# A change to a kernel

A Trainium2 kernel in Tile for eight cores. Each change is traced through the code before it is run; then its result is given, and at the end why.

## The inputs

From the reference program:

~~~python
D_MODEL = 1024
BATCH = 1
SEQ = 256
DEPTH = 2
HEAD_DIM = 64
H_A = 4
H_B = 4
H_C = 8
D_MIX = (H_A + H_B + H_C) * HEAD_DIM
IDX_HEADS = 8
IDX_DIM = 64
TOPK_MAX = 256
DILATIONS = ((128, 1), (512, 4), (2048, 16))
Q_BLOCK = 128
D_FF = 2816
N_MOD = 9
IN_COLS = 3 * D_MIX + IDX_HEADS * IDX_DIM + IDX_DIM + IDX_HEADS
EPS = 1e-6
kernel_name = 'hybrid_dsa_stickbreak_dilated_macaron_adaln'
_drawn_inputs = setup_float32
def setup_float32(seed: int = 0) -> dict:
    key = jax.random.key(0)
    ks = jax.random.split(key, 24)
    f32 = jnp.float32
    L, D = DEPTH, D_MODEL
    def nrm(k, shape, scale):
        return jax.random.normal(k, shape, f32) * scale
    def gain(k, shape):
        return 1.0 + 0.05 * jax.random.normal(k, shape, f32)
    return {
        'x': nrm(ks[0], (BATCH, SEQ, D), 1.0),
        'c': nrm(ks[1], (BATCH, D), 1.0),
        'w_ada': nrm(ks[2], (L, D, N_MOD * D), 0.5 * D ** -0.5),
        'b_ada': nrm(ks[3], (L, N_MOD * D), 0.02),
        'norm_ffn1': gain(ks[4], (L, D)),
        'w_gate1': nrm(ks[5], (L, D, D_FF), D ** -0.5),
        'w_up1': nrm(ks[6], (L, D, D_FF), D ** -0.5),
        'w_down1': nrm(ks[7], (L, D_FF, D), D_FF ** -0.5),
        'norm_mix': gain(ks[8], (L, D)),
        'w_in': nrm(ks[9], (L, D, IN_COLS), D ** -0.5),
        'qn_a': gain(ks[10], (L, HEAD_DIM)),
        'kn_a': gain(ks[11], (L, HEAD_DIM)),
        'qn_c': gain(ks[12], (L, HEAD_DIM)),
        'kn_c': gain(ks[13], (L, HEAD_DIM)),
        'g_out': gain(ks[14], (L, D_MIX)),
        'w_out': nrm(ks[15], (L, D_MIX, D), D_MIX ** -0.5),
        'norm_ffn2': gain(ks[16], (L, D)),
        'w_gate2': nrm(ks[17], (L, D, D_FF), D ** -0.5),
        'w_up2': nrm(ks[18], (L, D, D_FF), D ** -0.5),
        'w_down2': nrm(ks[19], (L, D_FF, D), D_FF ** -0.5),
    }
def setup_float32(seed=0):
    import zlib
    import numpy as np
    out = dict(_drawn_inputs(seed))
    spreads = {}
    factors = {'norm_ffn1': 3.479,
     'qn_a': 6.543,
     'kn_a': 7.548,
     'qn_c': 5.5,
     'kn_c': 6.939,
     'norm_ffn2': 4.286}
    for name, (base, spread) in spreads.items():
        noise = np.random.default_rng([zlib.crc32(name.encode()), seed]).standard_normal(out[name].shape)
        drawn = base * np.exp(spread * noise) if base else spread * noise
        out[name] = jnp.asarray(drawn.astype(out[name].dtype))
    for name, factor in factors.items():
        out[name] = (out[name] * factor).astype(out[name].dtype)
    return out
def setup_inputs():
    return {k: jnp.asarray(v).astype(jnp.bfloat16) for k, v in setup_float32(0).items()}
~~~

## The kernel

This version passes the check below. Parts that the changes do not touch are left out, as marked.

~~~python
import contextlib
import numpy as np
import concourse.bass as bass
from concourse import mybir
BF = mybir.dt.bfloat16
H16 = mybir.dt.float16
F32 = mybir.dt.float32
I32 = mybir.dt.int32
ALU = mybir.AluOpType
ACT = mybir.ActivationFunctionType
AX = mybir.AxisListType
GROUPS = [list(range(8))]
# ... lines 13 to 78 left out
def _body(tc, ins, out):
    nc = tc.nc
    cn = {k: nc.inline_tensor(v, name="c_" + k) for k, v in _consts().items()}
    with contextlib.ExitStack() as es:
# ... lines 83 to 85 left out
        def mm_tile(shape, dt=F32, name="mm"):
            return ps.tile(shape, dt, name=name, tag="mm", bufs=6)
        def sm_tile(shape, dt=F32, name="sm"):
            return ps.tile(shape, dt, name=name, tag="sm", bufs=2)
        def tmp(shape, dt, name, bufs=1):
            return rot.tile(shape, dt, name=name, tag=name, bufs=bufs)
        def mm(*a, **k):
            return nc.tensor.matmul(*a, **k)
# ... lines 94 to 96 left out
        def start(dst, src, after=None):
            i = nc.sync.dma_start(out=dst, in_=src)
            if after is not None:
                tc.add_manual_dep(i.ins, after.ins.name, SYNC, reason="gate")
            if len(chain) >= DEPTH:
                tc.add_manual_dep(i.ins, chain[-DEPTH].ins.name, SYNC, reason="pace")
# ... lines 103 to 105 left out
        def issue(n=None, after=None):
            n = len(todo) if n is None else n
            for dst, src in todo[:n]:
                start(dst, src, after)
            del todo[:n]
        rows = pool.tile([64, 128], BF, name="rows")
        nc.vector.memset(rows[:], 0.0)
        ada = {0: pool.tile([128, 9216], BF, name="ada0"), 1: None}
        def load_ada(l, m0, m1):
            dma(ada[l][:, m0 * 1024:m1 * 1024], ins["w_ada"][l][:, m0 * 1024:m1 * 1024])
# ... lines 116 to 119 left out
        crow = pool.tile([1, 128], BF, name="crow")
        nc.sync.dma_start(out=crow[:], in_=ins["c"][:, :])
        scr = pool.tile([128, 1], F32, name="scr")
        scr2 = pool.tile([128, 1], F32, name="scr2")
        nc.vector.memset(scr[:], 0.0)
        one = pool.tile([1, 1], BF, name="one")
        nc.vector.memset(one[:], 1.0)
# ... lines 127 to 154 stand in the diff
                t = pool.tile([128, 8, 352], BF, name=f"{n}{l}{i}", tag=n, bufs=2)
                s = ins[f"{nm}{i}"][l].rearrange("(j p) f -> p j f", p=128)
                for a in range(2):
                    dma(t[:, 4 * a:4 * a + 4], s[:, 4 * a:4 * a + 4])
                r.append(t)
            return r
        def load_down(l, i):
            d = pool.tile([128, 3, 1024], BF, name=f"wd{l}{i}", tag="wd", bufs=2)
            for b in range(2):
                dma(d[:, b, :], ins[f"w_down{i}"][l][b * 128:b * 128 + 128, :])
            dma(d[0:96, 2, :], ins[f"w_down{i}"][l][256:352, :])
            return d
        def alloc_in(l):
            return (pool.tile([128, 8, 648], BF, name=f"wi{l}"), pool.tile([128, 8, 512], BF, name=f"wh{l}"))
        def load_in(l, part):
            w = ins["w_in"][l]
            ti, th = win[l]
            if part == 0:
                s = w[:, 768:1352].rearrange("(j p) f -> p j f", p=128)
                for a in range(4):
                    dma(ti[:, 2 * a:2 * a + 2, 0:512], s[:, 2 * a:2 * a + 2, 0:512])
            else:
                dma(ti[:, :, 576:648], w[:, 1280:1352].rearrange("(j p) f -> p j f", p=128))
                dma(ti[:, :, 512:576], w[:, bass.ds(hd * 64 + 1608, 64)].rearrange("(j p) f -> p j f", p=128))
                for dst, off, idx in ((0, 0, hd), (64, 2120, pid), (128, 256, hd), (192, 2632, pid),
                                      (256, 512, hd), (320, 1864, hd), (384, 3144, pid), (448, 1352, hd)):
                    dma(th[:, :, dst:dst + 64], w[:, bass.ds(idx * 64 + off, 64)].rearrange("(j p) f -> p j f", p=128))
        def load_out(l):
            t = pool.tile([128, 12, 128], BF, name=f"wo{l}")
            dma(t[0:64, 0:8], ins["w_out"][l][512:1024, :].rearrange("(k p) f -> p k f", p=64))
            dma(t[64:128, 0:8], ins["w_out"][l][0:512, :].rearrange("(k p) f -> p k f", p=64))
            dma(t[0:64, 8:12], ins["w_out"][l][0:256, :].rearrange("(k p) f -> p k f", p=64))
# ... lines 187 to 201 stand in the diff
        gsc = pool.tile([128, 3], F32, name="gsc")
        nc.vector.memset(gsc[:], 0.5)
        nc.vector.memset(gsc[:, 1:2], 1.0)
        wz = pool.tile([128, 512], H16, name="wz")
        nc.vector.memset(wz[:], 0.0)
        def warm(n):
            t = mm_tile([128, 512], name="warm")
            for i in range(n):
                mm(t[:], lhsT=ident16[:], rhs=wz[:], start=True, stop=True)
# ... lines 211 to 215 left out
        def gather(dst, src, stream):
            exchange(dst, src, stream, repeat="R p f -> S p R f")
        def a2a(dst, src, stream):
            exchange(dst, src, stream, rearrange="R p S f -> S p R f")
        md = {l: pool.tile([128, 9], F32, name=f"md{l}") for l in range(2)}
        gain = {l: pool.tile([128, 3], F32, name=f"gain{l}") for l in range(2)}
        gates = {l: pool.tile([128, 3], F32, name=f"gate{l}") for l in range(2)}
        def mods_send(l, ms, name):
            nm = len(ms)
            p = sm_tile([128, nm, 8], name="pm" + name)
            for i, m in enumerate(ms):
                for b in range(8):
                    mm(p[:, i, b:b + 1], lhsT=ada[l][:, m * 1024 + b * 128:m * 1024 + b * 128 + 128], rhs=cond[:], start=True, stop=True)
            ms_ = pool.tile([128, 8, nm], F32, name="ms" + name)
            nc.scalar.copy(ms_[:], p[:].rearrange("p m b -> p b m"))
            mr = pool.tile([128, 8, nm], F32, name="mr" + name)
            a2a(mr[:], ms_[:], "M")
            return mr
        def mods_recv(l, mr, nm, name, spans):
            red = pool.tile([128, nm], F32, name="red" + name)
            first = nc.vector.tensor_reduce(out=red[:], in_=mr[:].rearrange("p r m -> p m r"), axis=AX.X, op=ALU.add)
            o = 0
            for a, b in spans:
                nc.vector.tensor_add(md[l][:, a:b], red[:, o:o + b - a], colt[:, l * 9 + a:l * 9 + b])
                o += b - a
            return first
        def gain_cols(l, s0, s1):
            nc.vector.scalar_tensor_tensor(out=gain[l][:, s0:s1], in0=md[l][:, 3 * s0 + 1:3 * s1 - 1:3], scalar=1.0,
# ... lines 244 to 250 stand in the diff
        xT = [pool.tile([128, 128], F32, name=f"xT{h}") for h in range(2)]
        xp = sm_tile([128, 256], BF, name="xp")
        for h in range(2):
            nc.tensor.transpose(xp[:, h * 128:(h + 1) * 128], x0[:, h, :], identb[:])
# ... lines 255 to 273 stand in the diff
            st = sm_tile([128, 1], name="st")
# ... lines 275 to 285 stand in the diff
            rb = [None, None]
            def r_first(h):
                ms = tmp([128, 1], F32, "msf", 2)
                nc.vector.tensor_reduce(out=ms[:], in_=rcv[:, h, :, 130:132].bitcast(F32).rearrange("p k c -> p c k"), axis=AX.X, op=ALU.add)
                rc = tmp([128, 1], F32, "rcf", 2)
# ... lines 291 to 301 stand in the diff
                if rc is not None:
                    rp = sm_tile([128, 128], name="rp")
                    mm(rp[:], lhsT=rc[:].to_broadcast([128, 128]), rhs=identf[:], start=True, stop=True)
                    rb[h] = tmp([128, 128], F32, "rbf", 2)
                    nc.scalar.copy(rb[h][:], rp[:])
                bc = tmp([128, 2], F32, "bcol", 3)
                nc.vector.tensor_copy(bc[0:n, :], p[0:n, :, 128])
                t1 = tmp([128, 2, 128], F32, "t1", 3)
                nc.vector.tensor_mul(t1[0:n, 0, :], p[0:n, 0, 0:128], rb[h][0:n, :])
                sg = tmp([128, 128], F32, "sg", 3)
                nc.scalar.activation(sg[0:n, :], t1[0:n, 0, :], ACT.Silu, bias=bc[0:n, 0:1])
                nc.vector.tensor_mul(t1[0:n, 1, :], p[0:n, 1, 0:128], rb[h][0:n, :])
                flush()
                def fin_():
                    nc.vector.scalar_tensor_tensor(out=hid[h][0:n, b, :], in0=t1[0:n, 1, :], scalar=bc[0:n, 1:2],
                                                   in1=sg[0:n, :], op0=ALU.add, op1=ALU.mult)
                pend.append(fin_)
                return first
# ... lines 320 to 335 left out
            def finish(h, rs):
                if nxt is None:
                    def last():
                        po = mm_tile([128, 128], name="po")
                        mm(po[:], lhsT=xT[h][:], rhs=identf[:], start=True, stop=False)
                        for k in range(8):
                            mm(po[:], lhsT=rs[:, k, :], rhs=dgate[:], start=False, stop=(k == 7))
                        xo = tmp([128, 128], BF, "xo", 2)
                        nc.vector.tensor_copy(xo[:], po[:])
                        gather(fin[:, h], xo[:], "AB"[h])
                        nc.sync.dma_start(out=out[0, h * 128:(h + 1) * 128, :], in_=fin[:, h].rearrange("p r f -> p (r f)"))
                    return last, lambda: None
                nl, ns, nr = nxt
                box = []
                def a():
                    acc = mm_tile([128, 128], name="acc")
                    for k in range(8):
                        mm(acc[:], lhsT=ident16[:], rhs=rs[:, k, :], start=(k == 0), stop=(k == 7))
                    residual(acc[:], l, s, h)
                    box.append(x_first(nl, ns, h))
                def b():
                    x_send(box[0], h, nr)
                return a, b
# ... lines 359 to 370 stand in the diff
            post = hook() if hook else None
            block(1, 1)
# ... lines 373 to 387 stand in the diff
                if i == 0 or n < 128:
                    k = sum(x[2] == n for x in blocks)
                    nc.scalar.copy(bc[0:n, i:i + k], pb[0:n, i:i + k])
            bd = tmp([128, nb, 128], H16, "bd" + name)
# ... lines 392 to 411 stand in the diff
            hs = (slice(0, 128), slice(128, 256))
            def own(j):
                return rm[:, bass.ds(hf, 1), j, 0:128].rearrange("p o t -> p (o t)")
            def stats(h):
                ms[h] = tmp([128, 1], F32, "ms", 2)
                nc.vector.tensor_reduce(out=ms[h][:], in_=rm[:, h, :, 130:132].bitcast(F32).rearrange("p k c -> p c k"), axis=AX.X, op=ALU.add)
                rc[h] = tmp([128, 1], F32, "rc", 2)
                nc.gpsimd.tensor_tensor(out=rc[h][:], in0=ms[h][:], in1=phalf[:, 0:1], op=ALU.pow)
                e2[h] = tmp([128, 1], F32, "e2", 2)
                nc.vector.tensor_scalar(out=e2[h][:], in0=ms[h][:], scalar1=EPS, scalar2=None, op0=ALU.mult)
                rinv[h] = tmp([128, 1], F32, "rinv", 2)
                nc.vector.tensor_mul(rinv[h][:], ms[h][:], rc[h][:])
            def spread(h):
                rp = sm_tile([128, 256], name="rp2")
                mm(rp[:, 128:256], lhsT=rinv[h][:].to_broadcast([128, 128]), rhs=identf[:], start=True, stop=False, skip_group_check=True)
                mm(rp[:, 0:128], lhsT=rc[h][:].to_broadcast([128, 128]), rhs=identf[:], start=False, stop=True, skip_group_check=True)
                nc.scalar.copy(rib[:, hs[h]], rp[:, 128:256])
# ... lines 429 to 435 stand in the diff
                        mm(pqk[:, q, hs[h]], lhsT=th[:, j, q * 128:q * 128 + 128], rhs=rm[:, h, j, 0:128],
                           start=(h == 0 and q == 0 and j == 0), stop=False, skip_group_check=True)
            def proj_v(h):
                for j in range(8):
                    mm(pv[:, h, :], lhsT=rm[:, h, j, 0:128], rhs=th[:, j, 256:448], start=(h == 0 and j == 0), stop=False, skip_group_check=True)
            def rank1(dst, lhsT, rhs):
                mm(dst, lhsT=lhsT, rhs=rhs, start=False, stop=True, skip_group_check=True)
            KK = tmp([128, 256], H16, "KK")
            ki2 = tmp([128, 256], H16, "ki2")
            QK = tmp([128, 2, 256], H16, "QK")
# ... lines 446 to 453 stand in the diff
                sqk = tmp([128, 2, 128], F32, "sqk", 2)
                nc.scalar.activation(sqk[:], pqk[:, :, hs[h]], ACT.Square)
                return sqk
            def norm1(h, sqk):
                pn = sm_tile([128, 4], name="pn")
                for q in range(2):
                    mm(pn[:, 2 * q:2 * q + 2], lhsT=sqk[:, q, :], rhs=blk[:], start=True, stop=True)
                nv = tmp([128, 4], F32, "nv", 2)
                nc.vector.tensor_scalar(out=nv[:], in0=pn[:], scalar1=1.0 / 64, scalar2=e2[h][:], op0=ALU.mult, op1=ALU.add)
                nr = tmp([128, 4], F32, "nr", 2)
                nc.gpsimd.tensor_tensor(out=nr[:], in0=nv[:], in1=phalf[:, 0:4], op=ALU.pow)
                return nr
            def norm2(h, nr):
                nk2 = tmp([128, 4, 64], F32, "nk2", 2)
                nc.scalar.copy(nk2[:], nr[:].unsqueeze(2).to_broadcast([128, 4, 64]))
                pnb = sm_tile([128, 2, 128], name="pnb")
                for q in range(2):
                    mm(pnb[:, q, :], lhsT=nk2[:, 2 * q:2 * q + 2, :].rearrange("p a b -> p (a b)"), rhs=identf[:], start=True, stop=True)
                nb = tmp([128, 2, 128], F32, "nb", 2)
                if h == 0:
                    nc.scalar.mul(nb[:, 0, :], pnb[:, 0, :], gam[:, l:l + 1])
                    nc.scalar.copy(nb[:, 1, :], pnb[:, 1, :])
                else:
# ... lines 477 to 507 stand in the diff
                for j in range(8):
                    mm(pqi[b // 2][:, b % 2, :], lhsT=ti[:, j, b * 128:b * 128 + 128], rhs=own(j), start=(b % 2 == 0 and j == 0), stop=False, skip_group_check=True)
            def bias_qi(b):
# ... lines 511 to 545 stand in the diff
                for g in range(2):
                    for q in range(2):
                        ksrc = (ki2 if q == 0 else KK)[64 * q:64 * q + 64, :]
# ... lines 549 to 556 stand in the diff
            nc.vector.tensor_add(S[:], psc[:], idxmask[:])
            qbr = tmp([128, 128], F32, "qbr")
            nc.scalar.copy(qbr[0:64, :], pqb[0:64, :])
            qb = tmp([128, 128], H16, "qb")
            nc.gpsimd.tensor_tensor(out=qb[0:64, :], in0=qbr[0:64, :], in1=rbq[0:64, bass.ds(hf * 128, 128)], op=ALU.mult)
            def topk():
# ... lines 563 to 569 left out
                        nc.vector.match_replace(out=nwk[:], in_to_replace=m8[:], in_values=wk[:], imm_value=-3.0e38)
                        wk = nwk
                        yield None
            tk = topk()
            def step(n):
                r = None
# ... lines 576 to 582 stand in the diff
            pz = mm_tile([128, 256], name="pz")
            mm(pz[:], lhsT=ident16[:], rhs=maskb[:], start=True, stop=False)
            mm(pz[:], lhsT=qb[0:64, :], rhs=KK[0:64, ::-1], start=False, stop=True)
            tz = tmp([128, 256], F32, "tz")
            nc.scalar.activation(tz[:], pz[:], ACT.Tanh, scale=1.0 / 16)
            uu = tmp([128, 256], F32, "uu")
            nc.gpsimd.tensor_scalar(out=uu[:], in0=tz[:], scalar1=-0.5, scalar2=0.5, op0=ALU.mult, op1=ALU.add)
# ... lines 590 to 592 left out
            rank1(pv[:, 1, :], rib[0:1, hs[1]], br[:, 0:192])
            raw = tmp([128, 2, 128], F32, "raw")
            nc.scalar.mul(raw[:, 0, :], pqk[:, 0, hs[1]], gam[:, l:l + 1])
            nc.scalar.copy(raw[:, 1, :], pqk[:, 1, hs[1]])
# ... lines 597 to 599 left out
            nc.vector.tensor_tensor_scan(out=pp[:, 1:257], data0=uu[:], data1=uu[:], initial=1.0, op0=ALU.mult, op1=ALU.bypass)
            ab = tmp([128, 256], H16, "ab")
# ... lines 602 to 612 left out
            pay = tmp([128, 264], H16, "payo")
# ... lines 614 to 691 left out
            poaq = sm_tile([128, 64], name="poaq")
            for b in range(2):
                mm(poaq[:], lhsT=pta[b][:], rhs=V[:, b, 0:64], start=(b == 0), stop=(b == 1))
            poa = mm_tile([128, 64], name="poa")
# ... lines 696 to 698 left out
            pay2 = tmp([128, 68], H16, "pay2")
            nc.scalar.activation(sqo[:], poaq[:], ACT.Square, scale=rls[:, 3:4], accum_out=sto[:, 3:4])
            nc.vector.scalar_tensor_tensor(out=pay2[:, 0:64], in0=poa[:], scalar=gcol[:, 2 + l:3 + l], in1=rlbs[:], op0=ALU.mult, op1=ALU.mult)
            nc.vector.scalar_tensor_tensor(out=pay2[:, 64:68].bitcast(F32), in0=sto[:, 3:4].to_broadcast([128, 2]), scalar=EPS / 4,
                                           in1=hmask[:], op0=ALU.add, op1=ALU.mult)
            od = pool.tile([128, 8, 68], H16, name=f"od{l}", tag="od")
            gather(od[:].bitcast(I32), pay2[:].bitcast(I32), "B")
            table(ACT.Silu)
            if post:
                post()
            warm(4)
            so = tmp([128, 6], F32, "so")
            ro = tmp([128, 6], F32, "ro")
# ... lines 712 to 766 stand in the diff
        fin = pool.tile([128, 2, 8, 128], BF, name="fin")
        nop = (lambda: None, lambda: None)
        gcol = pool.tile([128, 4], F32, name="gcol")
        gam = pool.tile([128, 2], F32, name="gam")
        for dst, off, idx in ((0, 512, pid), (64, 256, hd)):
            nc.scalar.dma_start(out=rows[32:34, dst:dst + 64], in_=ins["g_out"][:, bass.ds(idx * 64 + off, 64)])
        for dst in (0, 64):
            nc.scalar.dma_start(out=rows[34:36, dst:dst + 64], in_=ins["g_out"][:, bass.ds(hd * 64, 64)])
        for i, n in enumerate(("qn_a", "qn_c", "kn_a", "kn_c")):
# ... lines 776 to 782 stand in the diff
                nc.vector.tensor_copy(gcol[:], rt2[:, 0:4])
# ... lines 784 to 790 stand in the diff
        def hook0b():
            mrd = mods_send(0, [5, 6, 7, 8], "d")
            def post():
                mods_recv(0, mrd, 4, "d", ((5, 9),))
                gain_cols(0, 2, 3)
                gate_cols(0, 1, 3)
            return post
        mrc = []
        def hook1a():
# ... lines 800 to 811 stand in the diff
                maskb = load_const("maskb", [128, 256], cn["maskb"][bass.ds(hf, 1)].rearrange("o p f -> (o p) f"), H16)
                biasc = load_const("biasc", [128, 2, 384], cn["biasc"][bass.ds(pid, 1)].rearrange("o p s f -> (o p) s f"), H16)
                biasa = load_const("biasa", [128, 2, 256], cn["biasa"][bass.ds(pid, 1)].rearrange("o p s f -> (o p) s f"), H16)
                load_ada(0, 5, 7)
                load_ada(0, 7, 9)
                wo[0] = load_out(0)
                gu[0, 2] = load_gu(0, 2)
                wd[0, 2] = load_down(0, 2)
                ada[1] = pool.tile([128, 9216], BF, name="ada1")
                for m in range(0, 9, 2):
                    load_ada(1, m, min(m + 2, 9))
                n1 = len(todo)
                gu[1, 1] = load_gu(1, 1)
                wd[1, 1] = load_down(1, 1)
                win[1] = alloc_in(1)
                load_in(1, 1)
                load_in(1, 0)
                wo[1] = load_out(1)
            else:
                gu[1, 2] = load_gu(1, 2)
# ... lines 832 to 841 stand in the diff
~~~

## The check

Each version is built for the chip and then run in the instruction-level simulator with its race detector on. The run must end, and the outputs must be finite and agree with the reference within bounds. A version can fail by a data race, a semaphore race, a deadlock, NaN or inf, wrong values, a read of memory that it has not written, or a refusal by the build. The simulator fills memory that was never written with NaN and refuses most reads of bytes that still belong to an earlier tile. Tile gives a tile its slot at its first write; tiles of one tag take their slots in the order in which the code first writes them, while other ready work may be reordered; a deadlock over slots is found when the kernel is built.

## Change 1, to the kernel above

~~~diff
--- before.py
+++ after.py
@@ -127,28 +127,25 @@
         def table(fn):
             nc.scalar.activation(scr2[:], scr[:], fn)
         table(ACT.Silu)
-        for m in (0, 1, 3):
+        for m in (0, 1):
             load_ada(0, m, m + 1)
         issue()
-        pid = nc.partition_id()
-        hf = pid % 2
-        hd = pid // 2
+        for i, n in enumerate(("norm_ffn1", "norm_mix", "norm_ffn2")):
+            nc.scalar.dma_start(out=rows[18 + 2 * i:20 + 2 * i, :], in_=ins[n][:, :])
+        ident16 = pool.tile([128, 128], H16, name="ident16")
+        identb = pool.tile([128, 128], BF, name="identb")
         identf = pool.tile([128, 128], F32, name="identf")
-        nc.scalar.dma_start(out=identf[:], in_=cn["identf"][:, :])
+        nc.sync.dma_start(out=ident16[:], in_=cn["ident16"][:, :])
         x0 = pool.tile([128, 2, 128], BF, name="x0")
         dma(x0[:], ins["x"][0].rearrange("(h p) f -> p h f", p=128))
         bada = ins["b_ada"].rearrange("l (m c) -> (l m) c", c=1024)
-        nc.scalar.dma_start(out=rows[0:18, :], in_=bada[:, bass.ds(pid * 128, 128)])
+        pidp = nc.gpsimd.partition_id()
+        nc.gpsimd.dma_start(out=rows[0:18, :], in_=bada[:, bass.ds(pidp * 128, 128)])
         pc_ = sm_tile([128, 1], name="pcond")
         mm(pc_[:], lhsT=crow[:], rhs=one[:], start=True, stop=True)
         cond = pool.tile([128, 1], H16, name="cond")
         nc.scalar.activation(cond[:], pc_[:], ACT.Silu)
-        for i, n in enumerate(("norm_ffn1", "norm_mix", "norm_ffn2")):
-            nc.scalar.dma_start(out=rows[18 + 2 * i:20 + 2 * i, :], in_=ins[n][:, :])
-        ident16 = pool.tile([128, 128], H16, name="ident16")
-        identb = pool.tile([128, 128], BF, name="identb")
-        nc.vector.tensor_copy(identb[:], identf[:])
-        nc.vector.tensor_copy(ident16[:], identf[:])
+        nc.vector.tensor_copy(identb[:], ident16[:])
         def load_gu(l, i):
             r = []
             for n, nm in (("wg", "w_gate"), ("wu", "w_up")):
@@ -187,15 +184,17 @@
             return t
         gu, wd, win, wo = {}, {}, {}, {}
         gu[0, 1] = load_gu(0, 1)
-        issue()
+        issue(3)
+        pid = nc.partition_id()
+        hf = pid % 2
+        hd = pid // 2
         wd[0, 1] = load_down(0, 1)
-        load_ada(0, 2, 3)
-        load_ada(0, 4, 5)
+        load_ada(0, 2, 5)
         win[0] = alloc_in(0)
         load_in(0, 1)
         load_in(0, 0)
         blk = load_const("blk", [128, 2], cn["blk"][:, :], F32)
-        cst = pool.tile([128, 1], F32, name="cst")
+        cst = pool.tile([128, 1], BF, name="cst")
         nc.vector.memset(cst[:], 1.0 / 1024)
         phalf = pool.tile([128, 8], F32, name="phalf")
         nc.vector.memset(phalf[:], -0.5)
@@ -244,7 +243,7 @@
                                            in1=colt[:, 18 + 2 * s0 + l:17 + 2 * s1 + l:2], op0=ALU.add, op1=ALU.mult)
         def gate_cols(l, s0, s1):
             nc.vector.tensor_mul(gates[l][:, s0:s1], md[l][:, 3 * s0 + 2:3 * s1:3], gsc[:, s0:s1])
-        mra = mods_send(0, [0, 1, 3], "a")
+        mra = mods_send(0, [0, 1], "a")
         PW = 132
         def col_pay():
             return tmp([128, PW], H16, "pay", 4)
@@ -255,19 +254,21 @@
         rt = sm_tile([128, 32], BF, name="rt")
         nc.tensor.transpose(rt[:], rows[0:32, :], identb[0:32, 0:32])
         colt = pool.tile([128, 32], F32, name="colt")
+        sq0 = []
         for h in range(2):
             nc.vector.tensor_copy(xT[h][:], xp[:, h * 128:(h + 1) * 128])
+            sq0.append(tmp([128, 128], BF, "sq", 2))
+            nc.scalar.activation(sq0[h][:], xT[h][:], ACT.Square)
         nc.vector.tensor_copy(colt[:], rt[:])
+        nc.vector.tensor_copy(identf[:], ident16[:])
         pay0 = [col_pay() for _ in range(2)]
         def x_first(l, s, h):
             pay = col_pay()
-            sq = tmp([128, 128], F32, "sq", 2)
+            sq = tmp([128, 128], BF, "sq", 2)
             nc.scalar.activation(sq[:], xT[h][:], ACT.Square)
             nc.vector.tensor_scalar(out=pay[:, 0:128], in0=xT[h][:], scalar1=gain[l][:, s:s + 1], scalar2=None, op0=ALU.mult)
-            if s == 0:
-                nc.vector.tensor_copy(pay[:, 128:130], md[l][:, 0:4:3])
-            else:
-                nc.vector.tensor_copy(pay[:, 128:130], md[l][:, 3 * s:3 * s + 1].to_broadcast([128, 2]))
+            if s != 1:
+                nc.vector.tensor_copy(pay[:, 128:129], md[l][:, 3 * s:3 * s + 1])
             return pay, sq
         def x_send(ctx, h, rcv):
             pay, sq = ctx
@@ -275,11 +276,17 @@
             mm(st[:], lhsT=sq[:], rhs=cst[:], start=True, stop=True)
             nc.vector.tensor_scalar(out=pay[:, 130:132].bitcast(F32), in0=st[:], scalar1=EPS / 8, scalar2=None, op0=ALU.add)
             gather(rcv[:, h].bitcast(I32), pay[:].bitcast(I32), "AB"[h])
+        sh = {}
+        def shift_cols(l):
+            p = pool.tile([128, 2], H16, name=f"shp{l}")
+            nc.vector.tensor_copy(p[:], md[l][:, 3:4].to_broadcast([128, 2]))
+            sh[l] = pool.tile([128, 8, 2], H16, name=f"sh{l}")
+            gather(sh[l][:].bitcast(I32), p[:].bitcast(I32), "M")
         def new_rcv(l, s):
             return pool.tile([128, 2, 8, PW], H16, name=f"rcv{l}{s}", tag=f"rcv{s}")
         def residual(p, l, s, h):
             nc.vector.scalar_tensor_tensor(out=xT[h][:], in0=p, scalar=gates[l][:, s:s + 1], in1=xT[h][:], op0=ALU.mult, op1=ALU.add)
-        def ffn(l, i, s, rcv, nxt, prev, loads=(0, 0), hook=None):
+        def ffn(l, i, s, rcv, nxt, prev, loads=(0, 0), hook=None, pre=None):
             wg, wu = gu[l, i]
             d = wd[l, i]
             hid = [tmp([128, 3, 128], H16, "hid", 2) for _ in range(2)]
@@ -291,11 +298,13 @@
                 nc.gpsimd.tensor_tensor(out=rc[:], in0=ms[:], in1=phalf[:, 0:1], op=ALU.pow)
                 return rc
             pend = []
-            def block(h, b, rc=None):
+            def block(h, b, rc=None, mid=None):
                 o, n = MB[b]
                 p = mm_tile([128, 2, 129], name="pgu")
                 first = None
                 for q, w in enumerate((wg, wu)):
+                    if q and mid:
+                        mid()
                     for j in range(8):
                         x = mm(p[0:n, q, :], lhsT=w[:, j, o:o + n], rhs=rcv[:, h, j, 0:129], start=(j == 0), stop=(j == 7))
                         first = first or x
@@ -359,12 +368,13 @@
             rc = r_first(0)
             issue(loads[0], block(0, 0, rc))
             prev[0]()
-            block(0, 1)
-            prev[1]()
+            block(0, 1, None, prev[1])
             block(0, 2)
             if nxt is None:
                 dgate = tmp([128, 128], H16, "dgate")
                 nc.vector.tensor_scalar(out=dgate[:], in0=ident16[:], scalar1=gates[l][:, s:s + 1], scalar2=None, op0=ALU.mult)
+            if pre:
+                pre[0]()
             fA = finish(0, down(0))
             rc = r_first(1)
             issue(loads[1], block(1, 0, rc))
@@ -373,15 +383,16 @@
             if post:
                 post()
             fA[0]()
-            block(1, 2)
-            fA[1]()
+            block(1, 2, None, fA[1])
+            if pre:
+                pre[1]()
             return finish(1, down(1))
-        def bias_cols(l, rcv, blocks, name):
+        def bias_cols(l, blocks, name):
             nb = len(blocks)
             pb = mm_tile([128, nb], name="pb")
             for i, (w, o, n) in enumerate(blocks):
                 for j in range(8):
-                    mm(pb[0:n, i:i + 1], lhsT=w[:, j, o:o + n], rhs=rcv[:, 0, j, 129:130],
+                    mm(pb[0:n, i:i + 1], lhsT=w[:, j, o:o + n], rhs=sh[l][:, j, 0:1],
                        start=(j == 0 and i == 0), stop=(j == 7), skip_group_check=True)
             bc = tmp([128, nb], F32, "bc" + name)
             for i, (w, o, n) in enumerate(blocks):
@@ -392,20 +403,27 @@
             for i, (w, o, n) in enumerate(blocks):
                 nc.vector.tensor_scalar(out=bd[0:n, i, :], in0=ident16[0:n, :], scalar1=bc[0:n, i:i + 1], scalar2=None, op0=ALU.mult)
             return bd
-        def bias_row(l, rcv, parts):
+        def bias_row(l, parts):
             br = tmp([1, 200], H16, "brow")
             p = mm_tile([1, 200], name="pbr")
             d0 = 0
             for i, (w, o, n) in enumerate(parts):
                 for j in range(8):
-                    mm(p[:, d0:d0 + n], lhsT=rcv[:, 0, j, 129:130], rhs=w[:, j, o:o + n],
+                    mm(p[:, d0:d0 + n], lhsT=sh[l][:, j, 0:1], rhs=w[:, j, o:o + n],
                        start=(j == 0 and i == 0), stop=(j == 7), skip_group_check=True)
                 d0 += n
             nc.scalar.copy(br[:, 0:d0], p[:, 0:d0])
             return br
-        def mix(l, rcv, rm, nxt, prev, loads, loads2, hook, hook2):
+        def bias_kq(l, box):
             ti, th = win[l]
-            ms, rc, rinv, e2, rb = ([None, None] for _ in range(5))
+            box.append(bias_cols(l, ((th, 0, 128), (th, 128, 128), (ti, 512, 128), (th, 448, 64)), "k"))
+        def bias_vi(l, box):
+            ti, th = win[l]
+            box.append(bias_row(l, ((th, 256, 192), (ti, 640, 8))))
+            box.append(bias_cols(l, [(ti, b * 128, 128) for b in range(4)], "i"))
+        def mix(l, rm, nxt, prev, bias, loads, loads2, hook, hook2):
+            ti, th = win[l]
+            ms, rc, rinv, e2, pkk = ([None, None] for _ in range(5))
             rib = tmp([128, 256], H16, "rib")
             rbq = tmp([128, 256], F32, "rbq")
             rib_q = rib[:, bass.ds(hf * 128, 128)]
@@ -429,7 +447,9 @@
                 nc.scalar.copy(rbq[:, hs[h]], rp[:, 0:128])
             def proj_kk(h):
                 for j in range(8):
-                    mm(pkk[:, hs[h]], lhsT=ti[:, j, 512:640], rhs=rm[:, h, j, 0:128], start=(h == 0 and j == 0), stop=False, skip_group_check=True)
+                    x = mm(pkk[h][:], lhsT=ti[:, j, 512:640], rhs=rm[:, h, j, 0:128], start=(j == 0), stop=False)
+                    if h == 1 and j == 0:
+                        issue(loads, x)
             def proj_qk(h, qs=(0, 1)):
                 for q in qs:
                     for j in range(8):
@@ -446,8 +466,8 @@
             Q1, K1 = QK[:, 0, :], QK[:, 1, :]
             V = tmp([128, 2, 192], H16, "V")
             def evac_kk(h):
-                nc.vector.tensor_mul(KK[:, hs[h]], pkk[:, hs[h]], rbq[:, hs[h]])
-                nc.vector.tensor_mul(ki2[0:64, hs[h]], pkk[64:128, hs[h]], rbq[64:128, hs[h]])
+                nc.vector.tensor_mul(KK[:, hs[h]], pkk[h][:], rbq[:, hs[h]])
+                nc.vector.tensor_mul(ki2[0:64, hs[h]], pkk[h][64:128, :], rbq[64:128, hs[h]])
             def evac_v(h):
                 nc.scalar.mul(V[:, h, :], pv[:, h, :], rc[h][:])
             def norm0(h):
@@ -477,31 +497,33 @@
                     nc.scalar.copy(nb[:], pnb[:])
                 return nb
             table(ACT.Exp)
-            bd = bias_cols(l, rcv, ((th, 0, 128), (th, 128, 128), (ti, 512, 128), (th, 448, 64)), "k")
-            br = bias_row(l, rcv, ((th, 256, 192), (ti, 640, 8)))
-            prev[0]()
+            pkk[0] = mm_tile([128, 128], name="pkk")
+            proj_kk(0)
+            stats(0)
             pqk = mm_tile([128, 2, 256], name="pqk")
             proj_qk(0)
-            stats(0)
+            spread(0)
+            prev[0]()
             prev[1]()
-            pkk = mm_tile([128, 256], name="pkk")
-            proj_kk(0)
-            spread(0)
-            bi = bias_cols(l, rcv, [(ti, b * 128, 128) for b in range(4)], "i")
+            if not bias:
+                bias_kq(l, bias)
+                bias_vi(l, bias)
+            bd, br, bi = bias
+            rank1(pkk[0][:], bd[:, 2, :], rib[:, hs[0]])
+            evac_kk(0)
             for q in range(2):
                 rank1(pqk[:, q, hs[0]], bd[:, q, :], rib[:, hs[0]])
-            rank1(pkk[:, hs[0]], bd[:, 2, :], rib[:, hs[0]])
             sqA = norm0(0)
             pv = mm_tile([128, 2, 192], name="pv")
             proj_v(0)
             rank1(pv[:, 0, :], rib[0:1, hs[0]], br[:, 0:192])
             nrA = norm1(0, sqA)
-            evac_kk(0)
             evac_v(0)
-            for j in range(8):
-                x = mm(pkk[:, hs[1]], lhsT=ti[:, j, 512:640], rhs=rm[:, 1, j, 0:128], start=False, stop=False, skip_group_check=True)
-                if j == 0:
-                    issue(loads, x)
+            nbA = norm2(0, nrA)
+            nc.vector.tensor_mul(QK[:, :, hs[0]], pqk[:, :, hs[0]], nbA[:])
+            warm(3)
+            pkk[1] = mm_tile([128, 128], name="pkk")
+            proj_kk(1)
             stats(1)
             pqi = [mm_tile([128, 2, 128], name="pqi") for _ in range(2)]
             def proj_qi(b):
@@ -511,35 +533,29 @@
                 rank1(pqi[b // 2][:, b % 2, :], bi[:, b, :], rib_q)
             proj_qi(0)
             proj_qi(1)
-            spread(1)
             pwi = sm_tile([128, 8], name="pwi")
             for j in range(8):
                 mm(pwi[:], lhsT=own(j), rhs=ti[:, j, 640:648], start=(j == 0), stop=False)
+            spread(1)
             proj_qi(2)
-            mm(pwi[:], lhsT=rib[0:1, bass.ds(hf * 128, 128)], rhs=br[:, 192:200], start=False, stop=True)
-            rank1(pkk[:, hs[1]], bd[:, 2, :], rib[:, hs[1]])
+            rank1(pkk[1][:], bd[:, 2, :], rib[:, hs[1]])
+            evac_kk(1)
             bias_qi(0)
             bias_qi(1)
-            proj_qi(3)
-            bias_qi(2)
-            bias_qi(3)
+            qi = tmp([128, 4, 128], H16, "qi")
+            nc.scalar.copy(qi[:, 0:2], pqi[0][:])
+            mm(pwi[:], lhsT=rib[0:1, bass.ds(hf * 128, 128)], rhs=br[:, 192:200], start=False, stop=True)
             wsel = tmp([128, 8], F32, "wsel")
             nc.vector.tensor_copy(wsel[:], pwi[:])
             wdg = tmp([128, 8, 128], H16, "wdg")
             for h in (5, 7):
                 nc.gpsimd.tensor_scalar(out=wdg[:, h, :], in0=ident16[:], scalar1=wsel[:, h:h + 1], scalar2=None, op0=ALU.mult)
-            evac_kk(1)
-            qi = tmp([128, 4, 128], H16, "qi")
-            nc.scalar.copy(qi[:, 0:2], pqi[0][:])
+            proj_qi(3)
+            bias_qi(2)
+            bias_qi(3)
+            nc.scalar.copy(qi[:, 2:4], pqi[1][:])
             for h in (0, 2, 1, 3, 4, 6):
                 nc.vector.tensor_scalar(out=wdg[:, h, :], in0=ident16[:], scalar1=wsel[:, h:h + 1], scalar2=None, op0=ALU.mult)
-            nc.scalar.copy(qi[:, 2:4], pqi[1][:])
-            nbA = norm2(0, nrA)
-            pqb = sm_tile([128, 128], name="pqb")
-            for j in range(8):
-                mm(pqb[0:64, :], lhsT=th[:, j, 448:512], rhs=own(j), start=(j == 0), stop=False)
-            mm(pqb[0:64, :], lhsT=bd[0:64, 3, 0:64], rhs=rib[0:64, bass.ds(hf * 128, 128)], start=False, stop=True)
-            nc.vector.tensor_mul(QK[:, :, hs[0]], pqk[:, :, hs[0]], nbA[:])
             rl = tmp([128, 8, 256], H16, "rl")
             for gp in range(2):
                 pr = [mm_tile([128, 2, 256], name="pr") for _ in range(2)]
@@ -549,8 +565,11 @@
                         mm(pr[q][:, g, :], lhsT=qi[64 * q:64 * q + 64, 2 * gp + g, :], rhs=ksrc, start=True, stop=True)
                 nc.vector.tensor_scalar(out=rl[:, 4 * gp:4 * gp + 3:2, :], in0=pr[0][:], scalar1=0.0, scalar2=None, op0=ALU.max)
                 nc.scalar.activation(rl[:, 4 * gp + 1:4 * gp + 4:2, :], pr[1][:], ACT.Relu)
-            proj_qk(1, (0,))
-            psc = mm_tile([128, 256], name="psc")
+            pqb = sm_tile([128, 128], name="pqb")
+            for j in range(8):
+                mm(pqb[0:64, :], lhsT=th[:, j, 448:512], rhs=own(j), start=(j == 0), stop=False)
+            mm(pqb[0:64, :], lhsT=bd[0:64, 3, 0:64], rhs=rib[0:64, bass.ds(hf * 128, 128)], start=False, stop=True)
+            psc = sm_tile([128, 256], name="psc")
             for i, h in enumerate((0, 2, 1, 3, 4, 6, 5, 7)):
                 mm(psc[:], lhsT=wdg[:, h, :], rhs=rl[:, h, :], start=(i == 0), stop=(i == 7))
             S = tmp([128, 256], F32, "S")
@@ -576,7 +595,7 @@
                 for _ in range(n):
                     r = next(tk)
                 return r
-            proj_qk(1, (1,))
+            proj_qk(1)
             for q in range(2):
                 rank1(pqk[:, q, hs[1]], bd[:, q, :], rib[:, hs[1]])
             sqB = norm0(1)
@@ -712,55 +731,59 @@
             y3 = [tmp([128, 3, 128], H16, "y3", 2) for _ in range(2)]
             pyc = [mm_tile([128, 128], name="pyc") for _ in range(2)]
             pyb = [mm_tile([128, 128], name="pyb") for _ in range(2)]
+            pya = [mm_tile([128, 128], name="pya") for _ in range(2)]
             nc.vector.tensor_reduce(out=so[:, 0:4], in_=oc[:, :, 256:264].bitcast(F32).rearrange("p k c -> p c k"), axis=AX.X, op=ALU.add)
-            nc.vector.tensor_reduce(out=so[:, 4:6], in_=od[:, :, 64:68].bitcast(F32).rearrange("p k c -> p c k"), axis=AX.X, op=ALU.add)
-            for h in range(2):
-                nc.gpsimd.tensor_tensor(out=ro[:, h:6:2], in0=so[:, h:6:2], in1=phalf[:, 0:3], op=ALU.pow)
-            pyt, xs = [None, None], []
+            nc.gpsimd.tensor_tensor(out=ro[:, 0:4], in0=so[:, 0:4], in1=phalf[:, 0:4], op=ALU.pow)
             def heads_cb(h):
                 for k in range(8):
                     mm(pyc[h][:], lhsT=oc[0:64, k, hs[h]], rhs=wo[l][0:64, k, :], start=(k == 0), stop=(k == 7))
                     if k % 2 == 0:
                         mm(pyb[h][:], lhsT=oc[64:128, k + h, 0:128], rhs=wo[l][64:128, 4 + k // 2, :], start=(k == 0), stop=(k == 6))
             def heads_a(h):
-                pya = [mm_tile([128, 128], name="pya") for _ in range(2)]
                 for kk in range(4):
                     for t in range(2):
                         w = wo[l][0:64, 8 + kk, :] if t == 0 else wo[l][64:128, kk, :]
-                        x = mm(pya[t][64 * t:64 * t + 64, :], lhsT=od[64 * t:64 * t + 64, 2 * kk + h, 0:64], rhs=w, start=(kk == 0), stop=(kk == 3))
+                        x = mm(pya[h][64 * t:64 * t + 64, :], lhsT=od[64 * t:64 * t + 64, 2 * kk + h, 0:64], rhs=w, start=(kk == 0), stop=(kk == 3))
+                return x
+            def scale_cb(h):
                 nc.scalar.mul(y3[h][:, 0, :], pyc[h][:], ro[:, h:h + 1])
                 nc.vector.tensor_scalar(out=y3[h][:, 1, :], in0=pyb[h][:], scalar1=ro[:, 2 + h:3 + h], scalar2=None, op0=ALU.mult)
-                nc.vector.tensor_scalar(out=y3[h][0:64, 2, :], in0=pya[0][0:64, :], scalar1=ro[0:64, 4 + h:5 + h], scalar2=None, op0=ALU.mult)
-                nc.scalar.mul(y3[h][64:128, 2, :], pya[1][64:128, :], ro[64:128, 4 + h:5 + h])
-                return x
-            def join(h):
-                pyt = mm_tile([128, 128], name="pyt")
-                for g in range(3):
-                    mm(pyt[:], lhsT=y3[h][:, g, :], rhs=ident16[:], start=(g == 0), stop=(g == 2))
-                residual(pyt[:], l, 1, h)
+            pyt = [None, None]
+            def join(h, gs):
+                for g in gs:
+                    mm(pyt[h][:], lhsT=y3[h][:, g, :], rhs=ident16[:], start=(g == 0), stop=(g == 2))
             heads_cb(0)
+            heads_cb(1)
+            nc.vector.tensor_reduce(out=so[:, 4:6], in_=od[:, :, 64:68].bitcast(F32).rearrange("p k c -> p c k"), axis=AX.X, op=ALU.add)
+            nc.gpsimd.tensor_tensor(out=ro[:, 4:6], in0=so[:, 4:6], in1=phalf[:, 0:2], op=ALU.pow)
+            for h in range(2):
+                scale_cb(h)
             heads_a(0)
-            heads_cb(1)
-            join(0)
+            x = heads_a(1)
+            issue(loads2, x)
+            for h in range(2):
+                pyt[h] = sm_tile([128, 128], name="pyt")
+                join(h, (0, 1))
+            nc.vector.tensor_scalar(out=y3[0][:, 2, :], in0=pya[0][:], scalar1=ro[:, 4:5], scalar2=None, op0=ALU.mult)
+            nc.scalar.mul(y3[1][:, 2, :], pya[1][:], ro[:, 5:6])
+            join(0, (2,))
+            join(1, (2,))
+            residual(pyt[0][:], l, 1, 0)
             c0 = x_first(nxt[0], nxt[1], 0)
-            issue(loads2, heads_a(1))
+            residual(pyt[1][:], l, 1, 1)
             x_send(c0, 0, nxt[2])
-            join(1)
             c1 = x_first(nxt[0], nxt[1], 1)
             if hook2:
                 hook2()
             x_send(c1, 1, nxt[2])
             warm(2)
-        mods_recv(0, mra, 3, "a", ((0, 2), (3, 4)))
+        x = mods_recv(0, mra, 2, "a", ((0, 2),))
+        issue(2, x)
         gain_cols(0, 0, 1)
         rcv = new_rcv(0, 0)
-        sq0 = []
-        for h in range(2):
-            sq0.append(tmp([128, 128], F32, "sq", 2))
-            nc.scalar.activation(sq0[h][:], xT[h][:], ACT.Square)
         for h in range(2):
             nc.vector.tensor_scalar(out=pay0[h][:, 0:128], in0=xT[h][:], scalar1=gain[0][:, 0:1], scalar2=None, op0=ALU.mult)
-            x = nc.vector.tensor_copy(pay0[h][:, 128:130], md[0][:, 0:4:3])
+            x = nc.vector.tensor_copy(pay0[h][:, 128:129], md[0][:, 0:1])
             x_send((pay0[h], sq0[h]), h, rcv)
         issue(None, x)
         warm(6)
@@ -776,7 +799,7 @@
             c0 = 64 * (i % 2)
             nc.scalar.dma_start(out=rows[36 + 2 * (i // 2):38 + 2 * (i // 2), c0:c0 + 64], in_=ins[n][:, :])
         def hook0():
-            mrb = mods_send(0, [2, 4], "b")
+            mrb = mods_send(0, [2, 3, 4], "b")
             rt2 = sm_tile([128, 32], BF, name="rt2")
             nc.tensor.transpose(rt2[:], rows[32:64, :], identb[32:64, 32:64])
             def post():
@@ -784,7 +807,8 @@
                 colt2 = tmp([128, 4], F32, "colt2")
                 nc.vector.tensor_copy(colt2[:], rt2[:, 4:8])
                 nc.vector.scalar_tensor_tensor(out=gam[:], in0=colt2[:, 0:2], scalar=0.125, in1=colt2[:, 2:4], op0=ALU.mult, op1=ALU.mult)
-                mods_recv(0, mrb, 2, "b", ((2, 3), (4, 5)))
+                mods_recv(0, mrb, 3, "b", ((2, 5),))
+                shift_cols(0)
                 gain_cols(0, 1, 2)
                 gate_cols(0, 0, 1)
             return post
@@ -800,12 +824,15 @@
             mrc.append(mods_send(1, list(range(9)), "c"))
         def hook1():
             mods_recv(1, mrc[0], 9, "c", ((0, 9),))
+            shift_cols(1)
             gain_cols(1, 0, 3)
             gate_cols(1, 0, 3)
         end = nop
         for l in range(2):
             rm = new_rcv(l, 1)
-            end = ffn(l, 1, 0, rcv, (l, 1, rm), end, (0, 0) if l == 0 else (6, 8), hook0 if l == 0 else None)
+            bias = []
+            end = ffn(l, 1, 0, rcv, (l, 1, rm), end, (0, 0) if l == 0 else (4, 8), hook0 if l == 0 else None,
+                      None if l == 0 else (lambda: bias_kq(1, bias), lambda: bias_vi(1, bias)))
             if l == 0:
                 hmask = load_const("hmask", [128, 2], cn["hmask"][bass.ds(pid, 1)].rearrange("o p f -> (o p) f"), F32)
                 idxmask = load_const("idxmask", [128, 256], cn["idxmask"][bass.ds(hf, 1)].rearrange("o p f -> (o p) f"), F32)
@@ -832,10 +859,10 @@
                 wd[1, 2] = load_down(1, 2)
                 n1 = None
             rcv2 = new_rcv(l, 2)
-            mix(l, rcv, rm, (l, 2, rcv2), end, n1, 4 if l == 0 else 0, hook0b if l == 0 else None, hook1a if l == 0 else None)
+            mix(l, rm, (l, 2, rcv2), end, bias, n1, 4 if l == 0 else 0, hook0b if l == 0 else None, hook1a if l == 0 else None)
             if l == 0:
                 rcv = new_rcv(1, 0)
-                end = ffn(0, 2, 2, rcv2, (1, 0, rcv), nop, (5, 6), hook1)
+                end = ffn(0, 2, 2, rcv2, (1, 0, rcv), nop, (6, 7), hook1)
             else:
                 end = ffn(1, 2, 2, rcv2, None, nop)
                 end[0]()
~~~

### Trace

1. Hunks in order.
   - Setup: `ada[0]` slices reordered; `ident16` loaded by DMA, with `identb` and `identf` copied from it; `rows[0:18]` loaded on the gpsimd queue through `pidp`; `pid` later; `issue(3)`; `cst` in bf16.
   - Modulations: set "a" becomes [0, 1], set "b" becomes [2, 3, 4].
   - Payload: `sq` in bf16; columns 128 and 129 of `pay` written differently.
   - New `shift_cols`, tiles `shp{l}` and `sh{l}`, on stream "M".
   - `ffn`: `mid` and `pre` callbacks.
   - `bias_cols` and `bias_row` read `sh[l]`; new `bias_kq` and `bias_vi`.
   - `mix`: `pkk` split in two, `psc` moved to tag "sm", reordered.
   - Output projection: six "mm" tiles, `pya[h]` holding both halves, `pyt` in "sm".
   - Issue counts changed to (4, 8) and (6, 7).

2. Setup. `identb` is copied after the DMA into `ident16`. `identf` is copied beside `colt`, and its first printed uses are in `ffn` and `mix`. The line `cn["ident16"]` needs a key in `_consts()`, which is left out. The norm rows 18 to 23 and the bias rows 0 to 17 are disjoint, and both follow the memset. `bada` and `rows` are both bf16, so the gpsimd DMA needs no cast.

3. First loads. After `load_gu(0, 1)` the list holds x0 and four gate/up pieces. `issue(3)` sends x0 and both `wg` pieces. `issue(2, x)` sends both `wu` pieces, gated on the reduction of set "a". `issue(None, x)` sends the rest before `ffn(0, ...)`. Every weight has its DMA ahead of its reader.

4. Modulations. "a" fills md[0:2]; `gain_cols(0, 0, 1)` reads column 1. "b" fills md[2:5] from `ada` slices 2 to 4, loaded as one DMA. `shift_cols(0)` reads column 3 after that `mods_recv`, and writes both halves of `shp` by `to_broadcast([128, 2])`. The I32 view of `shp` is fully covered.

5. `sq` and `cst` are both bf16, so the matmul operands match; 1/1024 is exact in bf16. Rounding of the squares averages over 128 terms and is small.

6. Payload coverage. `PW = 132`, and `col_pay` returns `tmp([128, PW], H16, "pay", 4)` with no fill. For s of 0 or 2 the writes are 0:128, `pay[:, 128:129]` and 130:132. For s = 1, `if s != 1` skips the column write, leaving 128 and 129 both unwritten. At the start, `pay0[h][:, 128:129]` also leaves 129 out. The old lines always wrote 128:130.

7. Who reads those bytes? `gather(rcv[:, h].bitcast(I32), pay[:].bitcast(I32), "AB"[h])` reads all 66 words of each partition, word 64 being columns 128 and 129. Later consumers take `rcv[:, h, j, 0:129]` in `ffn`, 0:128 in `mix`, and 130:132 for the statistic. So the stale half never reaches arithmetic, yet the gather itself reads it.

8. Slots of tag "pay", four of them. `pay0` takes slots 0 and 1; x_first(0, 1) takes 2 and 3; x_first(0, 2) takes 0 and 1; x_first(1, 0) takes 2 and 3; x_first(1, 1) takes 0 and 1.
   On the first trips the unwritten column holds the NaN fill, moved as an integer word. From x_first(0, 2) on, the slot is reused and column 129 is not rewritten. At x_first(1, 1) column 128 still holds the value that the s = 2 payload wrote there, and no line rewrites it before the gather. That is a read of bytes belonging to an earlier tile of the slot, on every schedule. The body of `exchange` is left out, but the source handed to it is the whole tile.

9. Bias early for l = 1: are the weights issued? The list after `n1` is gu 4, wd 3, load_in(1, 1) 10, load_in(1, 0) 4, wo 3, or 24. `loads2` = 4 sends gu; (6, 7) sends 13, that is wd and load_in(1, 1). `bias_kq` reads `th` and ti 512:640, all sent. The 4 of (4, 8) sends ti 0:512 before `bias_vi`. This closes exactly.

10. PSUM slots in `mix`, tag "mm" with 6. Long-lived are `pqk` and `pv`. With `pkk[1]` and two `pqi` that makes five, and the warm tile has no reader. `pr` then runs four deep beside `pqk` and `pv`, which is six; `pqi` is freed by the two `qi` copies that come first. Tag "sm" with 2: `pwi` is open when `spread(1)` takes the second slot; that `rp2` frees through copies that do not need `pwi`. `pqb` and `psc` fill both slots, and each has a reader independent of the other. No cycle.

11. Output projection: `pyc`, `pyb`, `pya` are two each, six slots. Both `pyt` fill "sm"; the first `residual` frees one before `st` needs it. No cycle.

12. `pya[h][64 * t:64 * t + 64, :]` takes lhsT from partitions 64t. So two row tiles write one bank, where the old code used `pya[t]`, a bank per row tile. The Trainium skill's PSUM page quotes AWS that different row tiles cannot access one bank at the same time, while its measured error for row tiles is for one bank and one quadrant. Here t = 0 writes quadrants 0 and 1, and t = 1 writes quadrants 2 and 3. The start clears bits only in the quadrants written, so sums stay right. A bank conflict stays possible, but the same-quadrant case does not arise.

13. `mid` runs between the two `pgu` groups, after the first is closed, and its `st` is in another bank. `pkk[h]` opens with start at j = 0 in its own bank, and `rank1` closes it. `ro[:, 4:5]` and `ro[:, 5:6]` match the old 4 + h.

14. Weighing. Numerics, issue counts and slots close. The gather of `pay` over columns that `x_first` no longer writes is present on every schedule, and by the second layer it covers another tile's bytes. The shared `pya` bank ranks below it as only possible. Since the stale columns are never consumed, wrong values are not expected; what remains is the refusal of the read itself. The expected failure is that the gather's source read is refused.

Verdict before the run: it reads memory that it has not written, or goes out of bounds (chance of passing: 33 in 100).

### Result

The version read memory that it had not written, or went out of bounds.

~~~text
concourse.bass_interp.WorkerFailure: Worker process crashed during simulation: 1 (exit code 1), 2 (exit code 1), 4 (exit code 1), 7 (exit code 1), 8 (exit code 1)
Worker 1 raised RuntimeError: Attempt to read data for sbuf tensor pay_206 (id: 40) accessed memory that's partially uninitialized
(The other workers' errors are in this exception's `raised`, and on stderr.)
~~~

## Trying a fix

Steps 6 and 7 hold the fault. The read of `pay_206` is likely a first-trip `gather`, whose tag "pay" source lacks column 129, or both 128 and 129 for `s` = 1. A repair must write `pay[:, 128:130]` in `x_first` and in the `pay0` loop.

~~~diff
--- before.py
+++ after.py
@@ -268,6 +268,5 @@
             nc.scalar.activation(sq[:], xT[h][:], ACT.Square)
             nc.vector.tensor_scalar(out=pay[:, 0:128], in0=xT[h][:], scalar1=gain[l][:, s:s + 1], scalar2=None, op0=ALU.mult)
-            if s != 1:
-                nc.vector.tensor_copy(pay[:, 128:129], md[l][:, 3 * s:3 * s + 1])
+            nc.vector.tensor_copy(pay[:, 128:130], md[l][:, 3 * s:3 * s + 1].to_broadcast([128, 2]))
             return pay, sq
         def x_send(ctx, h, rcv):
@@ -784,5 +783,5 @@
         for h in range(2):
             nc.vector.tensor_scalar(out=pay0[h][:, 0:128], in0=xT[h][:], scalar1=gain[0][:, 0:1], scalar2=None, op0=ALU.mult)
-            x = nc.vector.tensor_copy(pay0[h][:, 128:129], md[0][:, 0:1])
+            x = nc.vector.tensor_copy(pay0[h][:, 128:130], md[0][:, 0:1].to_broadcast([128, 2]))
             x_send((pay0[h], sq0[h]), h, rcv)
         issue(None, x)
~~~

With 0:128, 128:130 and 130:132 written, all 132 columns of each payload are covered. For `s` = 1 the new read of `md[l]` column 3 follows the same `mods_recv` that `gain[l]` already needs, so no new wait cycle arises. No tile grows. A second fault may have been hidden: the added gathers on stream "M", or the two row tiles in one `pya` bank. These keep the chance moderate. Chance of passing: 68 in 100.

The patched version stopped with an error in the simulator.

~~~text
concourse.bass_interp.WorkerFailure: Worker process crashed during simulation: 1 (exit code 1), 2 (exit code 1), 3 (exit code 1), 4 (exit code 1), 5 (exit code 1), 6 (exit code 1), 7 (exit code 1), 8 (exit code 1)
Worker 1 raised RuntimeError: Attempt to read from psum tensor pkk_613 but that data is in the middle of an accumulation group.
(The other workers' errors are in this exception's `raised`, and on stderr.)
~~~

### A second try, on top of the first

The read that stopped the first try, `pay_206`, is gone from the message, and a fault that it hid now shows: `pkk_613` is read inside an open accumulation group. The change made `proj_kk` write `pkk[h][:]` with `start=(j == 0), stop=False` and dropped `skip_group_check=True`, so eight checked matmuls open a group. The ninth goes through `rank1`, whose `stop=True` comes with `skip_group_check=True`; likely a skipped matmul leaves the tracked group open. `evac_kk` then reads the tile. Before the change all nine skipped the tracking. A repair can let the ninth close the group in view of the check, as `pwi` and `pqb` do. Giving `proj_kk` the flag would only hide the group. Both halves need it; `pqk`, `pv` and `pqi` skip throughout.

~~~diff
--- before.py
+++ after.py
@@ -509,5 +509,5 @@
                 bias_vi(l, bias)
             bd, br, bi = bias
-            rank1(pkk[0][:], bd[:, 2, :], rib[:, hs[0]])
+            mm(pkk[0][:], lhsT=bd[:, 2, :], rhs=rib[:, hs[0]], start=False, stop=True)
             evac_kk(0)
             for q in range(2):
@@ -538,5 +538,5 @@
             spread(1)
             proj_qi(2)
-            rank1(pkk[1][:], bd[:, 2, :], rib[:, hs[1]])
+            mm(pkk[1][:], lhsT=bd[:, 2, :], rhs=rib[:, hs[1]], start=False, stop=True)
             evac_kk(1)
             bias_qi(0)
~~~

Each `pkk[h]` fills its own bank, and its ninth matmul covers the same 128 by 128 output as the eight before, so the checked stop closes exactly the group that was opened. The arithmetic and the slots stay as they were. The output projection has not yet been reached: its two partition halves of one `pya` bank, each with its own start, and the added gathers on stream "M" are the remaining risks. Chance of passing: 74 in 100.

The patched version passed the check.

The run confirms both repairs together, not on a chip. The `pay` lines cure the unwritten bytes and give up the narrowed column writes; the `pkk` lines let the check see the close, with operands and start and stop flags unchanged. "The read that stopped the first try, `pay_206`" is wrong: it stopped the failing version, and `pkk_613` stopped the first try. The second try's "Each `pkk[h]` fills its own bank" is too strong: the tile has a bank to itself, but its 128 fp32 columns take 512 bytes of the 2 KiB. The guess about skipped matmuls and the tool fits the pass. The last patch only quiets the check: the ninth matmul and its place before `evac_kk` are the same with and without it, so the sums were already complete when they were read.

## Why change 1 failed

The first rule comes from the message and the check: the source of a `gather` like this one must be written in every byte read, consumed or not. Before the change `x_first` and the `pay0` loop wrote 128:130 for every s, so the whole-tile gather had no gap.

The second rule comes from the first try's message and the pass after it: a group opened under the group check must be closed, before the data it has written is read, by a matmul that the check also sees. A stop given with `skip_group_check=True` does not count, although its arithmetic is complete. Before the change every matmul into `pkk`, the opening one included, carried that argument, so no tracked group was open when `evac_kk` read it. The change took it from the eight in `proj_kk` and left it inside `rank1`.

On a chip the stray columns would be copied as bits and never used: the printed readers take 0:129 in `ffn`, where 128 is written, 0:128 in `mix`, and 130:132 for the statistic. By the code, only the checker objects (not run).

The trace in hindsight. The forecast of the first failure was right; steps 6 and 7 decided it. Step 8 goes wrong where it has the NaN fill of the first trips "moved as an integer word": never-written bytes are refused even when no arithmetic uses them, and the failure needs no reused slot.

Step 13 says of `pkk[h]` that "`rank1` closes it". That holds for the sums but not for the group check, and the first try's run stopped there, so step 14 was wrong to count only the payload as a firm failure.

The patched version keeps the `pya` row-tile lines of step 12 and the gathers on stream "M". Its pass shows that the check accepts them and settles nothing about the chip. Steps 2 and 8 leaned on left-out `_consts` and `exchange`.

To carry over. When a change narrows or skips a write into a send buffer, compare the columns still written with the columns the send reads, including ones no consumer uses. When it brings a matmul group under the group check, see that the matmul that stops the group before its data is read is under it too.
